# A change to a kernel

A Trainium2 kernel in Tile. Each change is traced through the code before it is run; then its result is given, and at the end why.

## The inputs

From the reference program:

~~~python
D_MODEL = 1024
BATCH = 1
SEQ = 128
DEPTH = 2
DEC_BATCH = 1
DEC_SEQ = 512
PAST_LEN = 256
GRID_W = 64
N_MIXERS = 2
N_GDN = (DEPTH + 1) // 2
N_HYENA = DEPTH // 2
GDN_HEADS = 8
GDN_DK = 128
GDN_DV = 128
GDN_QK_W = GDN_HEADS * GDN_DK
GDN_V_W = GDN_HEADS * GDN_DV
GDN_CONV_W = 2 * GDN_QK_W + GDN_V_W
GDN_IN_W = GDN_CONV_W + GDN_V_W + 4 * GDN_HEADS
GDN_CONV_K = 5
CHUNK = 64
HY_ORDER = 2
HY_CONV_K = 3
HY_EMB = 33
HY_BANDS = (HY_EMB - 1) // 2
HY_FILTER_HID = 64
HY_TARGET = 1e-2
HY_SHORT_PCT = 0.3
HY_LONG_PCT = 1.5
HY_MAX_DECAY = math.log(HY_TARGET) / HY_SHORT_PCT
HY_MIN_DECAY = math.log(HY_TARGET) / HY_LONG_PCT
D_FF = (8 * D_MODEL + 3 * 256 - 1) // (3 * 256) * 256
POS_BASE = 10000.0
EPS = 1e-6
kernel_name = 'hybrid_gdn_hyena_diffusion_step'
~~~

The reference program's inputs, by name, type and shape:

~~~text
x_prompt: float32 [1, 128, 1024]
x_sample: float32 [1, 512, 1024]
state_delta: float32 [1, 1, 2, 8, 128, 128]
c: float32 [1, 1024]
c_ctx: float32 [1024]
ada_w: float32 [2, 1024, 6144]
ada_b: float32 [2, 6144]
norm1_g: float32 [2, 1024]
norm2_g: float32 [2, 1024]
gdn_w_in: float32 [1, 1024, 4128]
gdn_conv: float32 [1, 5, 3072]
gdn_a_log: float32 [1, 2, 8]
gdn_dt_bias: float32 [1, 2, 8]
gdn_onorm: float32 [1, 128]
gdn_w_out: float32 [1, 1024, 1024]
hy_w_in: float32 [1, 1024, 3072]
hy_b_in: float32 [1, 3072]
hy_conv: float32 [1, 3, 3072]
hy_f_w1: float32 [1, 33, 64]
hy_f_b1: float32 [1, 64]
hy_f_w2: float32 [1, 64, 64]
hy_f_b2: float32 [1, 64]
hy_f_w3: float32 [1, 64, 4096]
hy_freq: float32 [1, 64]
hy_skip: float32 [1, 2, 1024]
hy_w_out: float32 [1, 1024, 1024]
hy_b_out: float32 [1, 1024]
ffn_w_gu: float32 [2, 1024, 5632]
ffn_w_down: float32 [2, 2816, 1024]
final_g: float32 [1024]
~~~

## The kernel

This version passes the check below. Parts that the changes do not touch are left out, as marked.

~~~python
import math
from contextlib import ExitStack
import numpy as np
import concourse.bass as bass
import concourse.tile as tile
from concourse import mybir
from concourse._compat import with_exitstack
from concourse.masks import make_identity
F32 = mybir.dt.float32
F32R = mybir.dt.float32r
I32 = mybir.dt.int32
AF = mybir.ActivationFunctionType
# ... lines 13 to 20 left out
NT = NTOK // 128
# ... lines 22 to 64 left out
HALVES = (slice(0, 320), slice(320, 640))
DIAG = 128 * 128 + 128
PIECES = (
    ((0, slice(0, 128), slice(0, 128)), (1, slice(128, 320), slice(128, 320))),
    ((1, slice(320, 640), slice(0, 320)),),
)
CONDS = ((0, slice(0, 128)), (1, slice(128, 640)))
def _bc(ap, axis, n):
    shape = list(ap.shape)
    return ap.unsqueeze(axis).broadcast_to(shape[:axis] + [n] + shape[axis:])
class _Kernel:
    def __init__(self, ctx, tc, I, O):
        self.ctx, self.tc, self.I, self.O = ctx, tc, I, O
        self.nc = nc = tc.nc
        self.V, self.A, self.G, self.PE = nc.vector, nc.scalar, nc.gpsimd, nc.tensor
    def pool(self, stack, name, bufs=1, space=None, side=None):
# ... lines 81 to 87 left out
        raw = self.wp.tile([128, 1024], F32, tag="raw", name="raw", bufs=RAWS)
# ... lines 89 to 93 left out
    def wsplit(self, v, parts=1):
        nk = v.shape[1]
        wh = self.wp.tile([128, 8, 128], F32R, tag="wh", name="wh", bufs=2)
        wl = self.wp.tile([128, 8, 128], F32R, tag="wl", name="wl", bufs=2)
        m = (nk + parts - 1) // parts
        for k in range(0, nk, m):
            ks = slice(k, min(k + m, nk))
            self.A.copy(wh[:, ks, :], v[:, ks])
# ... lines 102 to 106 left out
        wh, wl = w
# ... lines 108 to 116 left out
        wh, wl = w
# ... lines 118 to 129 left out
        live = [[g, n, a, b, 0] for g, n, a, b in streams]
# ... lines 131 to 139 left out
    def rsqrt(self, pool, out, x, tag):
        V = self.V
        t = pool.tile(list(x.shape), F32, tag=tag, name=tag)
        V.tensor_scalar(
            out=out.bitcast(I32), in0=x.bitcast(I32), scalar1=-0.5, scalar2=1597463007.0,
            op0=ALU.mult, op1=ALU.add,
        )
        for _ in range(3):
            V.tensor_mul(t, out, out)
            V.scalar_tensor_tensor(out=t, in0=t, scalar=-0.5, in1=x, op0=ALU.mult, op1=ALU.mult)
            V.scalar_tensor_tensor(out=out, in0=t, scalar=1.5, in1=out, op0=ALU.add, op1=ALU.mult)
# ... lines 151 to 162 left out
    def ada(self, layer, g, psp, tag, raws, rawtag, bufs, n):
        w, A, V, PE = self.I["ada_w"], self.A, self.V, self.PE
# ... lines 165 to 167 left out
                raw = raws.tile([128, n], F32, tag=rawtag, name="raw", bufs=bufs)
# ... lines 169 to 179 left out
        A.copy(msb, ps)
# ... lines 181 to 191 left out
    def norm_cols(self, layer, which):
# ... lines 193 to 195 left out
        self.V.scalar_tensor_tensor(
            out=a, in0=sc, scalar=1.0, in1=_bc(self.cols_a[:, base : base + 8], 1, 2),
            op0=ALU.add, op1=ALU.mult,
# ... lines 199 to 208 left out
    def rstd_columns(self, pool, psp, tag, acc):
# ... lines 210 to 214 left out
        self.V.tensor_scalar(out=ms, in0=ps[:, :NT], scalar1=1.0 / D, scalar2=EPS,
                             op0=ALU.mult, op1=ALU.add)
        rs = pool.tile([128, NT], F32, tag="rs", name="rs")
        self.rsqrt(pool, rs, ms, "rs_t")
        return rs
    def rstd(self, pool, psp, tag, acc):
        return self.rstd_rows(pool, psp, tag, self.rstd_columns(pool, psp, tag, acc))
    def rstd_rows(self, pool, psp, tag, rs, dtag="diag", dbufs=1):
        diag = pool.tile([128, NTOK + 2], F32, tag=dtag, name="diag", bufs=dbufs)
        diag = diag[:, :NTOK].rearrange("p (t i) -> p t i", t=NT)
        self.V.tensor_mul(diag, _bc(self.ident, 1, NT), _bc(rs, 2, 128))
        out = pool.tile([128, NTOK], F32, tag="rbc", name="rbc", bufs=1)
        for hf in range(2):
            p2 = psp.tile([128, 512], F32, tag=tag, name="ps_rb")
            sl = HALVES[hf]
            flat = diag.rearrange("p t i -> p (t i)")
            self.PE.matmul(p2[:, :320], self.ones, flat[:, sl], start=True, stop=True)
            self.A.copy(out[:, sl], p2[:, :320])
# ... lines 233 to 235 left out
    def norm_apply(self, pool, x, rb, a, b, res):
        A, V = self.A, self.V
        for k in range(KD):
# ... lines 239 to 241 left out
            for c, sl in CONDS:
                A.activation(xn[:, sl], xn[:, sl], AF.Identity,
                             bias=b[:, c, k : k + 1], scale=a[:, c, k : k + 1])
            A.copy(xh, xn)
            V.tensor_sub(xl, xn, xh)
            res.append((xh, xl))
            yield
    def fold(self, xh, xl, k, x, a, b):
        self.A.copy(xh[:, 0:2], b[:, :, k])
        self.V.tensor_sub(xl[:, 0:2], b[:, :, k], xh[:, 0:2])
        for c, sl in CONDS:
            o = slice(sl.start + 2, sl.stop + 2)
            self.A.activation(xh[:, o], x[:, sl], AF.Copy, scale=a[:, c, k : k + 1])
            self.V.scalar_tensor_tensor(out=xl[:, o], in0=x[:, sl], scalar=a[:, c, k : k + 1],
                                        in1=xh[:, o], op0=ALU.mult, op1=ALU.subtract)
        return xh, xl
    def split_x(self, k, src):
        xh, xl = [t[:, :NTOK] for t in self.slot(k)]
        for out, sl in self.tokens(src):
            self.A.copy(xh[:, out], src[:, sl])
# ... lines 262 to 264 left out
    def tokens(src):
        n = src.shape[1]
        if n == NTOK:
            return ((slice(0, NTOK), slice(0, NTOK)),)
        off = n - NTOK
        return ((slice(0, 128), slice(0, 128)), (slice(128, NTOK), slice(128 + off, n)))
    def out_gemm(self, pool, pu, src, xs, gate, x_old, ab, bias=None):
        V = self.V
# ... lines 273 to 275 left out
        for d in range(KD):
# ... lines 277 to 280 left out
            for hf in range(2):
# ... lines 282 to 284 left out
                for c, sl, pl in PIECES[hf]:
# ... lines 286 to 292 left out
                    V.scalar_tensor_tensor(out=xt[:, sl], in0=src_, scalar=g, in1=xo[:, sl],
                                           op0=ALU.mult, op1=ALU.add)
            self.sumsq(pool, acc, xt, d == 0)
            fs = [pool.tile([128, NTOK + 2], F32R, tag=f"f{c}{d}", name=f"f{c}{d}") for c in "hl"]
            fx.append(self.fold(*fs, d, xt, *ab))
            x.append(xt)
        return x, acc, fx
    def ffn(self, pool, pg, pu, layer, x, acc, xs, done):
        A, V, I = self.A, self.V, self.I
        rb = acc2 = None
        gate = self.mod[layer][:, :, 40:48]
        for f0, nf, slots in ((0, 8, range(8)), (8, 8, (8, 9, 10, 11, 0, 1, 2, 3)),
                              (16, 6, (12, 13, 8, 9, 10, 11))):
            hs = []
            for f in range(f0, f0 + nf):
# ... lines 308 to 316 left out
                for hf in range(2):
                    fs = (slice(0, 322), slice(322, 642))[hf]
# ... lines 319 to 321 left out
                    p2 = pu.tile([128, 512], F32, tag="u", name="ps_u")
                    self.gemm(p2[:, : 320 + o], wu, xs, fs)
                    prods.append((p1, p2))
                    if hf == 0 and rb is None:
                        rs = self.rstd_columns(pool, pu, "u", acc)
                if rb is None:
                    rb = self.rstd_rows(pool, pu, "u", rs)
                for hf in range(2):
                    sl = HALVES[hf]
                    o = 2 - 2 * hf
                    p1, p2 = prods[hf]
                    if hf == 0:
                        V.tensor_copy(bias[:, 0], p1[:, 0:2])
                        V.tensor_copy(bias[:, 1], p2[:, 0:2])
# ... lines 336 to 338 left out
                    V.tensor_mul(h, p2[:, o : 320 + o], rb[:, sl])
                    for c, _, pl in PIECES[hf]:
                        A.activation(sg[:, pl], sg[:, pl], AF.Silu, bias=bias[:, 0, c : c + 1])
                        V.scalar_tensor_tensor(out=h[:, pl], in0=h[:, pl], scalar=bias[:, 1, c : c + 1],
                                               in1=sg[:, pl], op0=ALU.add, op1=ALU.mult)
                    A.copy(hh[:, sl], h)
                    V.tensor_sub(hl[:, sl], h, hh[:, sl])
                hs.append((hh, hl))
            for d in range(KD):
                wd = self.wtile(I["ffn_w_down"][layer], f0 * 128, nf, d * 128)
                for hf in range(2):
                    p1 = pg.tile([128, 512], F32, tag="g", name="ps_d")
                    self.gemm(p1[:, :320], wd, hs, HALVES[hf], nk=nf)
                    for c, sl, pl in PIECES[hf]:
                        V.scalar_tensor_tensor(out=x[d][:, sl], in0=p1[:, pl],
                                               scalar=gate[:, c, d : d + 1], in1=x[d][:, sl],
                                               op0=ALU.mult, op1=ALU.add)
# ... lines 356 to 361 left out
    def start(self):
        nc, A, V, PE, I = self.nc, self.A, self.V, self.PE, self.I
# ... lines 364 to 366 left out
        self.pg = self.pool(ctx, "pg", 3, PSUM)
# ... lines 368 to 371 left out
        self.G.memset(self.ones, 1.0)
# ... lines 373 to 379 left out
        self.xp = self.pool(ctx, "xt")
        rows = lambda ap: ap.rearrange("(a b) -> a b", b=128)
        with ExitStack() as st:
# ... lines 383 to 393 left out
            for k in range(KD):
                ks = slice(k * 128, (k + 1) * 128)
# ... lines 396 to 399 left out
                xtok.append(xt)
# ... lines 401 to 406 left out
            self.G.memset(self.sc, 0.0)
# ... lines 408 to 411 left out
            def features(k):
# ... lines 413 to 418 left out
                A.copy(xk[:, :128], pc[:, :128])
                pos = _bc(rowt[:, k, :], 2, 64) if k < 4 else _bc(colt[:, k - 4, :], 1, 8)
                V.tensor_add(xk[:, 128:].rearrange("p (r c) -> p r c", r=8),
                             pl.rearrange("p (r c) -> p r c", r=8), pos)
                x.append(xk)
# ... lines 424 to 438 left out
            def modulation():
                yield from self.ada(0, 0, psp, "m", self.wp, "raw", RAWS, 1024)
                a, b = self.norm_cols(0, 0)
                rs = self.rstd_columns(p, psp, "m", acc)
                yield
                rb = self.rstd_rows(p, psp, "m", rs)
# ... lines 445 to 462 left out
    def sine(self, p, out, pss, bias, freq, n):
        V = self.V
# ... lines 465 to 471 left out
        for ps in pss:
            m = ps.shape[1]
            V.tensor_scalar(out=arg[:, c : c + m], in0=ps, scalar1=bias, scalar2=freq, op0=ALU.add,
                            op1=ALU.mult)
            c += m
        V.tensor_scalar(out=kf, in0=arg, scalar1=1.0 / (2 * math.pi), scalar2=magic,
                        op0=ALU.mult, op1=ALU.add)
        V.tensor_scalar(out=kf, in0=kf, scalar1=magic, scalar2=None, op0=ALU.subtract)
        for c in (c1, c2, c3):
            V.scalar_tensor_tensor(out=arg, in0=kf, scalar=-c, in1=arg, op0=ALU.mult, op1=ALU.add)
# ... lines 482 to 484 left out
    def filters(self, p, psp):
        nc, A, V, PE, I = self.nc, self.A, self.V, self.PE, self.I
# ... lines 487 to 500 left out
        halves = (slice(0, 512), slice(512, 1024))
        def load_w3(hf):
            w3 = self.wp.tile([128, 2, 512], F32, tag="raw", name="fw3", bufs=RAWS)
# ... lines 504 to 506 left out
        def load_win(hf):
            win = []
            for t in range(5):
                w = p.tile([128, 512], F32, tag=f"win{t}", name=f"win{t}")
                nc.sync.dma_start(w, I["k_win"][t * 128 : (t + 1) * 128, halves[hf]])
                win.append(w)
            return win
        def split(src, tag, shape, hi=None, lo=None):
            hi = p.tile(shape, F32R, tag=tag + "h", name=tag + "h") if hi is None else hi
            lo = p.tile(shape, F32R, tag=tag + "l", name=tag + "l") if lo is None else lo
            A.copy(hi, src)
# ... lines 518 to 524 left out
        for i in range(2):
            fm = self.wp.tile([128, 2, 2, 256], F32, tag="raw", name="fm", bufs=RAWS)
            nc.sync.dma_start(fm, I["k_fm"][2 * i : 2 * i + 2].rearrange("a (t p) j -> p a t j", p=128))
            fms.append(fm)
# ... lines 529 to 532 left out
        def layer(out, w, src, n, col):
            pss = []
            for sl in (slice(0, 512), slice(512, 640)):
                ps = psp.tile([128, 512], F32, tag="m", name="ps_h")[:n, : sl.stop - sl.start]
                self.sine_mm = PE.matmul(ps, w, src[:, sl], start=True, stop=True).ins
                pss.append(ps)
            return self.sine(p, out, pss, fv[:n, col : col + 1], fv[:n, 2:3], n)
# ... lines 540 to 547 left out
        for o, i in ((hnh, hsh), (hnl, hsl)):
            A.copy(o[0:64], i[0:64])
            self.neg = A.activation(o[64:128], i[64:128], AF.Copy, scale=-1.0).ins
# ... lines 551 to 553 left out
        def taps(n, s, cs, w3h, w3l, win):
# ... lines 555 to 559 left out
            for t in range(5):
                ts_ = slice(t * 128, (t + 1) * 128)
# ... lines 562 to 567 left out
                if s == 0 and t in (0, 4):
                    self.G.tensor_tensor(out=e[0:1], in0=e[0:1], in1=skip, op=ALU.add)
                if t < 4:
                    eh = p.tile([128, 512], F32R, tag="eh", name="eh", bufs=7)
                    el = p.tile([128, 512], F32R, tag="el", name="el", bufs=7)
                    tiles.append(split(e, "", None, eh, el))
                else:
                    tiles.append(e)
            return tiles
        def spectrum(n, s, cs, tiles):
# ... lines 578 to 580 left out
            A.copy(ho, pf)
            nc.sync.dma_start(self.h_ctx[n, :, s, cs], ho)
            pp = {}
            for par in range(2):
                for jt in range(2):
                    js = slice(jt * 128, (jt + 1) * 128)
# ... lines 587 to 594 left out
            for jt in range(2):
                es = p.tile([128, 512], F32, tag="es", name="es", bufs=1)
                A.copy(es, pp[jt, 0])
# ... lines 598 to 621 left out
    def gdn(self, xs):
        nc, A, V, G, PE, I = self.nc, self.A, self.V, self.G, self.PE, self.I
        W = I["gdn_w_in"][0]
        with ExitStack() as st:
# ... lines 626 to 641 left out
            self.o_dram = self.dp.tile([H, 128, NTOK], F32, tag="od", name="o_dram")
# ... lines 643 to 645 left out
            self.lt = []
            eyeb = _bc(_bc(self.eye64, 1, 2), 2, NT)
            for i in range(2):
                lt = p.tile([128, 2, NT, 2, 128], F32, tag=f"lt{i}", name="lt")
                G.memset(lt, 0.0)
                if i == 0:
                    z = lt.rearrange("p d t c i -> p (d t c i)")
                    n = self.bd_dram.shape[0]
                    for a, e in ((0, n // 256 * 128), (n // 256 * 128, n)):
                        m = (e - a) // 128
                        nc.sync.dma_start(self.bd_dram[a:e].rearrange("(p x) -> p x", p=128), z[:, :m])
# ... lines 657 to 662 stand in the diff
            self.bn = p.tile([128, 272], F32, tag="bn", name="bn")
            G.memset(self.bn, 0.0)
            hd = [{} for _ in range(H)]
            def all_adas():
                for layer, g in ((0, 1), (0, 2), (1, 0), (1, 1)):
                    yield from self.ada(layer, g, self.pd, "d", self.wp, "raw", RAWS, 1024)
            adas = all_adas()
            def some_adas(n):
                for _ in range(n):
                    next(adas, None)
                    yield
            os_ = []
            def finish(hs):
                for h in hs:
                    os_.append(self.gdn_finish(h, hd[h]))
                    yield
            for h in range(-3, H):
                ph = 0 if h < 0 else 1 if h < 5 else 2
                streams = []
                def add(name, stream, n, slots):
                    streams.append((EMIT.index(name), stream, n, *slots))
                if 0 <= h:
                    add("scan", self.gdn_scan(h, hd[h]), 30, PERIOD["scan"])
                if 1 <= h:
                    add("norm", self.gdn_norm(h - 1, hd[h - 1]), 4, PERIOD["norm"])
                if 0 <= h + 2 < H:
                    add("pre", self.gdn_pre(h + 2, hd[h + 2]), 14, PERIOD["pre"][ph])
                    add("query", self.gdn_query(h + 2, hd[h + 2]), 3, PERIOD["query"])
                if 0 <= h + 1 < H:
                    add("chunks", self.gdn_chunks(h + 1, hd[h + 1]), 11, PERIOD["chunks"][ph])
                if 0 <= h + 3 < H:
                    for i, t in zip(GEMM_ORDER, PERIOD["gemm"][ph]):
                        e = t + PERIOD["gemm_len"][ph]
                        n = 11 if i == 1 else 6
                        add("gemm", self.gdn_gemm(W, xs, h + 3, i, hd[h + 3]), 9, (t, e))
                        add("conv", self.gdn_conv(h + 3, i, hd[h + 3]), n, (e, e + n))
                for g, (hp, *slots) in enumerate(GATES):
                    if hp == h:
                        add("gate", self.gdn_gate(W, xs, g, hd[g]), 9, slots)
                n, *slots = LOADS[h + 3]
                if n:
                    add("loads", some_adas(n), n, slots)
                if h == H - 1:
                    add("finish", finish(range(H - 2)), H - 2, PERIOD["finish"])
# ... lines 707 to 717 left out
    def gates(self, xs, kg_small):
        nc, A, V, G, PE, I = self.nc, self.A, self.V, self.G, self.PE, self.I
# ... lines 720 to 735 left out
        for hf in range(2):
            ps = self.pg.tile([128, 512], F32, tag="g", name="ps_ab")
            self.gemm(ps[:, :320], w, xs, HALVES[hf])
            A.copy(abT[:, HALVES[hf]], ps[:, :320])
        ab = p.tile([128, NT, 32], F32, tag="o", name="ab", bufs=2)
        for t0, tn in ((0, 4), (4, 1)):
            ps = pm.tile([128, 512], F32, tag="m", name="ps_abt")
            for t in range(t0, t0 + tn):
                PE.transpose(ps[:, (t - t0) * 128 : (t - t0 + 1) * 128],
                             abT[:, t * 128 : (t + 1) * 128], self.ident)
            V.tensor_copy(ab[:, t0 : t0 + tn, :],
                          ps.rearrange("p (t c) -> p t c", t=4)[:, :tn, 96:128])
# ... lines 748 to 750 left out
        V.tensor_add(u, ab[:, :, 0:16], _bc(dtb, 1, NT))
        def softplus(out, x):
            t = mk("sp_t")
            V.scalar_tensor_tensor(out=t, in0=x, scalar=-1.0, in1=x, op0=ALU.mult, op1=ALU.max)
            A.activation(t, t, AF.Exp, scale=-1.0)
            A.activation(t, t, AF.Ln, bias=self.ones[:, 0:1])
            V.scalar_tensor_tensor(out=out, in0=x, scalar=0.0, in1=t, op0=ALU.max, op1=ALU.add)
# ... lines 758 to 760 left out
        V.tensor_scalar(out=nA, in0=nA, scalar1=-1.0, scalar2=None, op0=ALU.mult)
        V.tensor_mul(g, g, _bc(nA, 1, NT))
        lnb = mk("lnb")
        nb = mk("nb")
        V.tensor_scalar(out=nb, in0=ab[:, :, 16:32], scalar1=-1.0, scalar2=None, op0=ALU.mult)
        softplus(lnb, nb)
        flat = lambda t: t.rearrange("p t c -> p (t c)")
# ... lines 768 to 771 left out
        PE.matmul(ps[:, 80:160], blk, flat(g), start=True, stop=True)
        for c in range(2):
            PE.matmul(ps[:, 160 + 80 * c : 240 + 80 * c], sel[c], flat(g), start=True, stop=True)
# ... lines 775 to 777 left out
                          ps[:, d * 40 : d * 40 + 40].rearrange("p (t h) -> p t h", t=NT))
        off = mk("off")
        V.tensor_add(off, gc, lnb)
        V.tensor_scalar(out=off, in0=off, scalar1=-1.0, scalar2=None, op0=ALU.mult)
        kt = mk("kt_")
        V.tensor_add(flat(kt), flat(off), ps[:, 80:160])
        mp = lambda tag: p.tile(shp, F32, tag=tag, name=tag)
        self.kt0 = mp("kt0")
        A.activation(self.kt0, kt, AF.Exp)
        self.egl = p.tile([128, 2, NT, 16], F32, tag="egl", name="egl")
# ... lines 788 to 803 stand in the diff
                PE.matmul(px, blk, r.rearrange("p h i -> p (h i)"), start=True, stop=True)
                xx = p.tile([128, 8, 64], F32, tag="ktok", name="xx", bufs=4)
                V.tensor_add(xx, px.rearrange("p (h i) -> p h i", h=8),
                             _bc(off[:, t, d * 8 : d * 8 + 8], 2, 64))
                V.tensor_add(xx, xx, _bc(negm[:, d, :], 1, 8))
                A.activation(xx, xx, AF.Exp)
                nc.sync.dma_start(self.X[:, :, d, t, :].rearrange("h p i -> p h i"), xx)
    def gdn_gemm(self, W, xs, h, i, hd):
        p = self.gp
        w = self.wtile(W, 0, KD, i * D + h * 128, 2)
        xp = p.tile([128, 648], F32, tag="xp", name="xp", bufs=2)
        for z in (slice(0, 2), slice(130, 134), slice(646, 648)):
            self.G.memset(xp[:, z], 0.0)
        for hf in range(2):
            ps = self.pg.tile([128, 512], F32, tag="g", name="ps_p")
            yield from self.gemm_parts(ps[:, :320], w, xs, HALVES[hf], per=6)
            for c, sl, pl in PIECES[hf]:
                o = 2 + 4 * c
                self.A.copy(xp[:, sl.start + o : sl.stop + o], ps[:, pl])
        hd["xp", i] = xp
    def gdn_conv(self, h, i, hd):
        A, V, p = self.A, self.V, self.gp
        xp = hd.pop(("xp", i))
        acc = p.tile([128, 644], F32, tag="cacc", name="cacc", bufs=2)
        ft = i * 8 + h
        for k in range(5):
            wc = self.cols_b[:, k * 24 + ft : k * 24 + ft + 1]
            if k == 0:
                A.activation(acc, xp[:, 0:644], AF.Copy, scale=wc)
            else:
                for c in range(0, 644, 644):
                    e = c + 644
                    V.scalar_tensor_tensor(out=acc[:, c:e], in0=xp[:, k + c : k + e], scalar=wc,
                                           in1=acc[:, c:e], op0=ALU.mult, op1=ALU.add)
# ... lines 838 to 847 left out
    def gdn_squares(self, src, ss, names, keep=None):
        A, p = self.A, self.gp
        for t0, tn in ((0, 4), (4, 1)):
            ps = self.pg.tile([128, 512], F32, tag="g", name=names)
            for t in range(t0, t0 + tn):
                self.PE.transpose(ps[:, (t - t0) * 128 : (t - t0 + 1) * 128], src(t), self.ident)
            if keep is not None:
                A.copy(keep[:, t0 : t0 + tn, :], ps.rearrange("p (t d) -> p t d", t=4)[:, :tn, :])
            for t in range(t0, t0 + tn):
                j = p.tile([128, 128], F32, tag="junk", name="junk")
                A.activation(j, ps[:, (t - t0) * 128 : (t - t0 + 1) * 128], AF.Square,
                             accum_out=ss[:, t : t + 1])
            yield
    def gdn_keys(self, h, hd):
        V, p, kc = self.V, self.gp, hd["kc"]
        xr = hd["X"] = p.tile([128, 2, NT, 64], F32, tag="X", name="X", bufs=1)
        self.nc.sync.dma_start(xr, self.X[h])
        yield
        ktok = hd["ktok"] = p.tile([128, NT, 128], F32, tag="ktok", name="ktok", bufs=4)
        sse = p.tile([128, NT], F32, tag="ss", name="ss", bufs=2)
        yield from self.gdn_squares(lambda t: kc[:, t * 128 : (t + 1) * 128], sse, "ps_kt", ktok)
        V.tensor_scalar(out=sse, in0=sse, scalar1=EPS, scalar2=None, op0=ALU.add)
        r = p.tile([128, NT], F32, tag="rr", name="rr", bufs=2)
        self.rsqrt(p, r, sse, "rr_t")
        rinv = hd["rinv"] = p.tile([128, NT], F32, tag="rinv", name="rinv", bufs=4)
# ... lines 873 to 880 stand in the diff
    def gdn_query(self, h, hd):
        V, p, qk = self.V, self.gp, hd["qk"]
        ss = p.tile([128, NT], F32, tag="ss", name="ss", bufs=2)
        yield from self.gdn_squares(lambda t: qk[:, t, 64:192], ss, "ps_qt")
        pw = self.pg.tile([128, 512], F32, tag="g", name="ps_sw")
        self.PE.matmul(pw[:, :NT], self.swap, ss, start=True, stop=True)
        eq = hd["eq"] = p.tile([128, NT], F32, tag="eq", name="eq", bufs=4)
        V.tensor_scalar(out=eq, in0=pw[:, :NT], scalar1=EPS, scalar2=128 * EPS, op0=ALU.add,
                        op1=ALU.mult)
    def gdn_pre(self, h, hd):
        nc, A, V, G, PE = self.nc, self.A, self.V, self.G, self.PE
        p = self.gp
        kc, qc = hd["kc"], hd.pop("qc")
        qk = hd["qk"] = p.tile([128, NT, 256], F32, tag="qk", name="qk", bufs=3)
# ... lines 895 to 898 left out
        A.copy(kv, kc.rearrange("p (t c i) -> p t c i", t=NT, c=2))
# ... lines 900 to 902 left out
        for t0, tn in TS:
            pf = self.pg.tile([128, 512], F32, tag="g", name="ps_kk")
            for t in range(t0, t0 + tn):
                cs = slice((t - t0) * 128, (t - t0 + 1) * 128)
# ... lines 907 to 910 left out
            pv = pf.rearrange("p (t s i) -> p t s i", t=4, s=2)[:, :tn]
            for d in range(2):
                V.tensor_mul(fa[:, d, t0 : t0 + tn], pv, _bc(xr[:, d, t0 : t0 + tn, :], 2, 2))
        yield
        ft = self.ft_dram[h % 2]
        for c in range(2):
            rs = slice(64 * c, 64 * c + 64)
            nc.scalar.dma_start(
                ft.rearrange("(n x) -> n x", n=2 * NT)[:, c * 4160 : c * 4160 + 4096]
                .rearrange("n (j i) -> j n i", i=64),
                fa[rs, :, :, 0, :].rearrange("p d t i -> p (d t) i"))
# ... lines 922 to 930 left out
        V.tensor_scalar(out=bv[0:40], in0=ln[0:40], scalar1=-1.0, scalar2=None, op0=ALU.mult)
        V.tensor_scalar(out=bv[64:104], in0=ln[64:104].rearrange("p j i -> p i j"), scalar1=-1.0,
                        scalar2=None, op0=ALU.mult)
        V.tensor_copy(zz[:n, 1:464:66], bn[:n, 1:240:34])
        yield
        for b in (2, 4, 8):
# ... lines 937 to 945 left out
            for x, y, o in ((u, z1, t3), (z0, t3, zo)):
                if b == 2:
                    q = [pr[:n, i * 16 : i * 16 + 16].rearrange("p (m r c) -> p m r c", m=4, r=2)
                         for i in range(2)]
                    for k in range(2):
                        V.tensor_mul(q[k], _bc(x[:, :, :, k], 3, 2), _bc(y[:, :, k, :], 2, 2))
# ... lines 952 to 954 left out
                for i in range(m):
                    q = pr[:n, : b ** 3].rearrange("p (r c k) -> p r c k", r=b, c=b)
                    V.tensor_mul(q, _bc(x[:, i], 2, b), _bc(y[:, i].rearrange("p k c -> p c k"), 1, b))
                    V.tensor_reduce(out=o[:, i], in_=q, axis=AX.X, op=ALU.add)
# ... lines 959 to 977 left out
        hd.update(fa=fa, tm=tm, tt=tt)
    def gdn_chunks(self, h, hd):
        nc, A, V, G, PE = self.nc, self.A, self.V, self.G, self.PE
        p, pm, ident = self.gp, self.pm, self.ident
        lt = self.lt[h % 2]
        fa, tm, tt, rinv, vt = hd["fa"], hd["tm"], hd["tt"], hd["rinv"], hd["vt"]
        for d in range(2):
            pc = pm.tile([128, 512], F32, tag="m", name="ps_c")
            for t in range(NT):
                for c in range(2):
                    rs = slice(64 * c, 64 * c + 64)
                    PE.matmul(pc[rs, t * 64 : t * 64 + 64], fa[rs, d, t, 0, :],
                              tm[rs, d, t, 64 * c : 64 * c + 64], start=True, stop=True)
# ... lines 991 to 996 left out
            V.tensor_mul(tm[:, d].rearrange("p t (c i) -> p t c i", c=2), _bc(view(pc), 2, 2),
                         _bc(self.lmask[:, d], 1, NT))
            for c in range(2):
                rs = slice(64 * c, 64 * c + 64)
                A.copy(tt[rs, d, :, 64 - 64 * c : 128 - 64 * c], view(pa)[rs])
            yield
        y = fa.rearrange("p d t s i -> p d t (s i)")
        for k in range(3):
            cur = y if k else tt
            for ds, ts in ((slice(0, 1), slice(0, 4)), (slice(1, 2), slice(0, 4)),
                           (slice(0, 2), slice(4, 5))):
# ... lines 1008 to 1011 left out
                        PE.matmul(ps[:, n : n + 128], tm[:, d, t, :], cur[:, d, t, :],
                                  start=True, stop=True)
                        n += 128
                pick = lambda x: (x[:, ds.start, ts] if ds.stop - ds.start == 1 else x[:, ds, ts.start])
                pv = ps[:, :n].rearrange("p (t i) -> p t i", i=128)
                if k < 2:
                    V.tensor_sub(pick(y), pick(tt), pv)
                else:
                    for c in range(2):
# ... lines 1021 to 1034 stand in the diff
        nc, A, V, PE = self.nc, self.A, self.V, self.PE
# ... lines 1036 to 1041 stand in the diff
        for d in range(2):
            s = p.tile([128, 128], F32, tag=f"s1{d}", name="s", bufs=2)
            nc.sync.dma_start(s, self.I["state_delta"][0, 0, d, h])
            state[1, d] = s
        steps = []
        for i in range(8):
            steps.append([(1, 0, 2 + i), (1, 1, 9 - i)])
            if i < 2:
                steps.append([(0, 0, i), (0, 1, 1 - i)])
        for pair in steps:
# ... lines 1052 to 1058 stand in the diff
                              start=True, stop=True)
# ... lines 1060 to 1094 stand in the diff
                s2 = p.tile([128, 128], F32, tag=f"s{seq}{d}", name="s", bufs=2)
                if (seq, d) in state:
                    V.scalar_tensor_tensor(out=s2, in0=state[seq, d], scalar=self.egl[:, c, t, x : x + 1],
                                           in1=p3, op0=ALU.mult, op1=ALU.add)
                else:
                    V.tensor_copy(s2, p3)
                state[seq, d] = s2
            yield
        for d in range(2):
            nc.sync.dma_start(self.O[2][0, 0, d, h], state[0, d])
        hd["o"] = o
    def gdn_norm(self, h, hd):
        A, V, PE, p = self.A, self.V, self.PE, self.gp
        o = hd["o"]
        m = p.tile([128, NT], F32, tag="om", name="om", bufs=2)
        V.scalar_tensor_tensor(out=m, in0=hd["oss"], scalar=1.0 / 128, in1=hd["eq"], op0=ALU.mult,
                               op1=ALU.add)
        f = p.tile([128, NT], F32, tag="of", name="of", bufs=2)
        self.rsqrt(p, f, m, "of_t")
        yield
        for t in range(NT):
            A.activation(o[:, t, :], o[:, t, :], AF.Copy, scale=f[:, t : t + 1])
        oT = p.tile([128, NTOK], F32, tag="oT", name="oT")
        for t0, tn in ((0, 4), (4, 1)):
            ps = self.pm.tile([128, 512], F32, tag="m", name="ps_oT")
            for t in range(t0, t0 + tn):
                PE.transpose(ps[:, (t - t0) * 128 : (t - t0 + 1) * 128], o[:, t, :], self.ident)
            pv = ps.rearrange("p (t c i) -> p t c i", t=4, c=2)[:, :tn]
            ov = oT.rearrange("p (t c i) -> p t c i", t=NT, c=2)[:, t0 : t0 + tn]
            for c in range(2):
                A.activation(ov[:, :, 1 - c, :], pv[:, :, c, :], AF.Copy, scale=self.onorm[:, 0:1])
            yield
        hd["done"] = hd.get("gate", False)
# ... lines 1128 to 1138 left out
        A, p = self.A, self.gp
# ... lines 1140 to 1148 left out
    def gdn_finish(self, h, hd):
        o = hd.get("oT")
        if o is None:
            o = self.gp.tile([128, NTOK], F32, tag="qk", name="og", bufs=3)
# ... lines 1153 to 1156 left out
    def hyena(self, xs, acc):
        nc, A, V, G, PE, I = self.nc, self.A, self.V, self.G, self.PE, self.I
        with ExitStack() as st:
            p = self.hp = self.pool(st, "hy")
            self.pc = self.pool(st, "pc", 5, PSUM)
            cf = self.wp.tile([128, 2, 2, 256], F32, tag="raw", name="cf", bufs=RAWS)
# ... lines 1163 to 1165 left out
            A.copy(cfh, cf)
# ... lines 1167 to 1174 left out
            V.tensor_scalar(out=nbin, in0=self.cols_c[:, 72:96], scalar1=-1.0, scalar2=None, op0=ALU.mult)
# ... lines 1176 to 1188 left out
            def splits():
                for k in range(6):
                    zs.append(self.split_x(k, fin[k]))
                    yield
            def norm():
                rs = self.rstd_columns(p, self.pc, "c", acc)
                yield
                self.hy_rb = self.rstd_rows(p, self.pc, "c", rs, "u", 10)
# ... lines 1197 to 1207 left out
    def hy_project(self, xs, g, i, parts, norm=None):
        us = parts[i] = []
        pss = []
        for ct in range(2):
            w = self.wtile(self.I["hy_w_in"][0], 0, KD, (i * 8 + g * 2 + ct) * 128)
            for hf in range(2):
                ps = self.pg.tile([128, 512], F32, tag="g", name="ps_hp")
                pss.append(ps)
                yield from self.gemm_parts(ps[:, : 322 - 2 * hf], w, xs, (slice(0, 322), slice(322, 642))[hf])
                if norm is not None and len(pss) in (2, 3):
                    next(norm, None)
                if norm is not None and len(pss) == 3:
                    us.append(self.hy_conv(i * 8 + g * 2, pss[0:2]))
            if ct == 1 or norm is None:
                us.append(self.hy_conv(i * 8 + g * 2 + ct, pss[2 * ct :]))
    def hy_conv(self, ft, pss):
        A, V, p = self.A, self.V, self.hp
        wsum, nbin = self.hy_v
        xp = p.tile([128, 644], F32, tag="xp", name="xp", bufs=2)
        tap = [self.cols_c[:, k * 24 + ft : k * 24 + ft + 1] for k in range(3)]
        for hf, ps in enumerate(pss):
            o = 2 - 2 * hf
            if hf == 0:
                bw = p.tile([128, 2], F32, tag="bw", name="bw", bufs=2)
                V.tensor_scalar(out=bw, in0=ps[:, 0:2], scalar1=self.cols_c[:, 72 + ft : 73 + ft],
                                scalar2=wsum[:, ft : ft + 1], op0=ALU.add, op1=ALU.mult)
                for c, pads in ((0, slice(0, 130, 129)), (1, slice(130, 644, 513))):
                    A.activation(xp[:, pads], ps[:, c : c + 1].broadcast_to([128, 2]), AF.Identity,
                                 scale=-1.0, bias=nbin[:, ft : ft + 1])
# ... lines 1237 to 1241 left out
        for c, sl in ((0, slice(0, 130)), (1, slice(130, 642))):
            A.activation(u[:, sl], xp[:, sl], AF.Identity, scale=tap[0], bias=bw[:, c : c + 1])
        for k in (1, 2):
            V.scalar_tensor_tensor(out=u, in0=xp[:, k : k + 642], scalar=tap[k], in1=u,
                                   op0=ALU.mult, op1=ALU.add)
        return u
    def hy_order(self, g, n, z, parts, out):
        nc, A, V, G, PE, p, pc = self.nc, self.A, self.V, self.G, self.PE, self.hp, self.pc
        cfh, cfl, cc = self.hy_c
        ident = self.ident
        gs = slice(g * 256, g * 256 + 256)
        pms = []
        for ct in range(2):
# ... lines 1255 to 1257 left out
            G.tensor_tensor(out=f[:, 0, :], in0=a, in1=b, op=ALU.add)
            G.tensor_tensor(out=f[:, 1, :], in0=a, in1=b, op=ALU.subtract)
            pms.append(f)
# ... lines 1261 to 1263 left out
        for it in range(2):
# ... lines 1265 to 1271 left out
            A.copy(h_, ps)
            V.tensor_sub(l_, ps, h_)
            ph.append(h_)
            pl.append(l_)
            yield
        ys = []
        for jt in range(2):
# ... lines 1279 to 1281 left out
            js = slice(jt * 128, jt * 128 + 128)
            ab = []
            for m in range(2):
# ... lines 1285 to 1290 left out
                ab.append(ps)
# ... lines 1292 to 1304 left out
            for t, nm in ((t1, "ya"), (t3, "yb")):
                yh, yl = mk(nm + "h", 2, F32R), mk(nm + "l", 2, F32R)
                A.copy(yh, t)
                V.tensor_sub(yl, t, yh)
                yy.append((yh, yl))
            ys.append(yy)
# ... lines 1311 to 1314 left out
        A.copy(zc, pz[:, :256])
# ... lines 1316 to 1331 left out
        for ct in range(2):
            cs = slice(ct * 128, ct * 128 + 128)
            fin = n == 1
            zo = p.tile([128, 642], F32, tag="zfin" if fin else "u", name="zo", bufs=8 if fin else 10)
            pv = pc.tile([128, 512], F32, tag="c", name="ps_g")
            for gi in range(2):
                c = 0
                for m in range(2):
                    e = gi if m == 0 else 1 - gi
                    for jt in range(2):
                        yh, yl = ys[jt][m]
                        for a_, b_ in ((yh, cfh), (yl, cfh), (yh, cfl)):
                            PE.matmul(pv[:, gi * 256 : gi * 256 + 256], a_[:, e, cs], b_[:, m, jt, :],
# ... lines 1345 to 1348 left out
            A.copy(g1, pv[:, 0:256])
            y = p.tile([128, 512], F32, tag="y", name="y", bufs=1)
            V.tensor_add(y[:, 0:512:2], g1, pv[:, 256:512])
            V.tensor_sub(y[:, 511::-2], g1, pv[:, 256:512])
# ... lines 1353 to 1358 left out
            out.append(zo)
        return out
    def run(self):
        nc, A, V, PE, I = self.nc, self.A, self.V, self.PE, self.I
        xs = self.start()
        os_ = self.gdn(xs)
        with ExitStack() as st:
# ... lines 1366 to 1376 left out
            def done(d):
                nc.sync.dma_start(self.x_dram[1][d], x[d])
                xs.append(self.fold(*self.slot(d), d, x[d], *ab))
            acc = self.ffn(p, self.pg, pu, 0, x, acc, fx, done)
        zs = self.hyena(xs, acc)
        with ExitStack() as st:
# ... lines 1383 to 1387 left out
            def done(d):
                V.tensor_scalar(out=x[d], in0=x[d], scalar1=self.cols_b[:, 120 + d : 121 + d],
                                scalar2=None, op0=ALU.mult)
                if d % 4 < 3:
                    return
                for t in range(NT):
# ... lines 1394 to 1397 left out
                    if d == 3:
                        y = p.tile([128, NTOK + 2], F32, tag=f"fh{t}", name="yt")[:, :512]
                        A.copy(y, ps)
                        yt.append(y)
                    else:
                        last.append(ps)
            acc = self.ffn(p, self.pg, pu, 1, x, acc, fx, done)
            rs = self.rstd_columns(p, self.pg, "g", acc)
            for t in range(NT):
                dst = self.O[0][0] if t == 0 else self.O[1][0, (t - 1) * 128 : t * 128, :]
                V.tensor_scalar(out=yt[t], in0=yt[t], scalar1=rs[:, t : t + 1], scalar2=None, op0=ALU.mult)
                nc.sync.dma_start(dst[:, 0:512], yt[t])
                y = p.tile([128, NTOK + 2], F32, tag=f"fl{t}", name="yb")[:, :512]
                A.activation(y, last[t], AF.Copy, scale=rs[:, t : t + 1])
# ... lines 1412 to 1415 left out
def _tables():
# ... lines 1417 to 1428 left out
    for seq, idx in ((NLAT, order), (NCTX, np.arange(NCTX))):
        t = (np.arange(seq, dtype=f32) * f32(1.0 / (seq - 1)))[:, None]
        w = f32(2.0 * math.pi / seq) * np.arange(seq, dtype=f32)[:, None]
# ... lines 1432 to 1434 left out
        zs.append(z[idx].T)
        wins.append(np.exp((-t * deltas[None, :]).astype(f64)).astype(f32)[idx])
# ... lines 1437 to 1453 left out
    same = hf[:, None] == hf[None, :]
# ... lines 1455 to 1459 left out
    cols += [np.where(x, 0.0, -1e30) for x in incl]
    K["k_gate"] = np.concatenate([np.asarray(c, dtype=f32) for c in cols], axis=1)
    q, qi = n // 16, n[None, :] // 16
    own = hf[:, None] == hf[None, :]
    cols = [own & (q[:, None] > qi), own & (q[:, None] < qi)]
    cols += [r[:, None] == i[None, :], n[:, None] == (n[None, :] + 64) % 128]
    K["k_gdn"] = np.concatenate([np.asarray(c, dtype=f32) for c in cols], axis=1)
    return {k: np.ascontiguousarray(v, dtype=f32) for k, v in K.items()}
_OUTS = [((1, NCTX, D), "float32"), ((1, NLAT, D), "float32"), ((1, 1, 2, H, 128, 128), "float32")]
# ... lines 1469 to 1475 stand in the diff
        arrays[f"in_{name}_dram"] = a
        I[name] = nc.dram_tensor(f"in_{name}_dram", a.shape, mybir.dt.from_np(a.dtype),
                                 kind="ExternalInput").ap()
    for i, (shape, dtype) in enumerate(_OUTS):
        O.append(nc.dram_tensor(f"out_{i}_dram", shape, mybir.dt.from_np(np.dtype(dtype)),
                                kind="ExternalOutput").ap())
    with tile.TileContext(nc) as tc:
        kernel_body(tc, I, O)
    r = _run(nc, [arrays], core_ids=[0])
    return tuple(r.results[0][f"out_{i}_dram"] for i in range(len(_OUTS)))
~~~

## The check

Each version is built for the chip and then run in the instruction-level simulator with its race detector on. The run must end, and the outputs must be finite and agree with the reference within bounds. A version can fail by a data race, a semaphore race, a deadlock, NaN or inf, wrong values, a read of memory that it has not written, or a refusal by the build. The simulator fills memory that was never written with NaN and refuses most reads of bytes that still belong to an earlier tile. Tile gives a tile its slot at its first write; tiles of one tag take their slots in the order in which the code first writes them, while other ready work may be reordered; a deadlock over slots is found when the kernel is built.

## Change 1, to the kernel above

~~~diff
--- before.py
+++ after.py
@@ -657,6 +657,15 @@
                 V.tensor_copy(lt[64:128, :, :, 0, 64:128], eyeb[64:128])
                 V.tensor_copy(lt[0:64, :, :, 1, 0:64], eyeb[0:64])
                 self.lt.append(lt)
+            self.vyz, self.kts = [], []
+            for i in range(2):
+                vyz = p.tile([128, NT, 2, 128], F32, tag=f"vyz{i}", name="vyz")
+                G.memset(vyz, 0.0)
+                self.vyz.append(vyz)
+            for i in range(5):
+                kt = p.tile([128, 2, 2, NT], F32, tag=f"kt{i}", name="kt")
+                G.memset(kt, 1.0)
+                self.kts.append(kt)
             self.zz = p.tile([128, 528], F32, tag="zz", name="zz")
             G.memset(self.zz, 0.0)
             G.memset(self.zz[:, 0:496:33], 1.0)
@@ -788,16 +797,19 @@
         A.activation(self.egl.rearrange("p c t x -> p (c t x)"), ps[:, 160:320], AF.Exp)
         e = mk("e_")
         A.activation(e, gc, AF.Exp)
-        self.ne = mp("ne")
-        V.tensor_scalar(out=self.ne, in0=e, scalar1=-1.0, scalar2=None, op0=ALU.mult)
+        self.sy = p.tile([128, 2, NT, 16], F32, tag="sy", name="sy")
+        for c in range(2):
+            rs = slice(64 * c, 64 * c + 64)
+            V.tensor_scalar(out=self.sy[rs, c], in0=e[rs], scalar1=-1.0, scalar2=None, op0=ALU.mult)
         ps2 = pm.tile([128, 512], F32, tag="m", name="ps_sw")
         PE.matmul(ps2[:, :80], swap, flat(e), start=True, stop=True)
-        self.esw = mp("esw")
-        V.tensor_copy(flat(self.esw), ps2[:, :80])
+        for c in range(2):
+            ro = slice(64 - 64 * c, 128 - 64 * c)
+            V.tensor_copy(flat(self.sy[ro, c]), ps2[ro, :80])
         self.X = self.dp.tile([H, 128, 2, NT, 64], F32, tag="Xd", name="X_dram")
         for t in range(NT):
             for d in range(2):
-                r = p.tile([128, 8, 64], F32, tag="vy", name="r", bufs=2)
+                r = p.tile([128, 8, 64], F32, tag=f"od{d}", name="r")
                 G.tensor_tensor(out=r, in0=_bc(g[:, t, d * 8 : d * 8 + 8], 2, 64),
                                 in1=_bc(tric[:, d, :], 1, 8), op=ALU.mult)
                 px = pm.tile([128, 512], F32, tag="m", name="ps_x")
@@ -873,8 +885,11 @@
         V.tensor_mul(rinv, r, sse)
         r2 = p.tile([128, NT], F32, tag="r2", name="r2", bufs=2)
         V.tensor_mul(r2, r, r)
-        kt = hd["kt"] = p.tile([128, 2, NT], F32, tag="kt", name="kt", bufs=5)
-        V.tensor_mul(kt, self.kt0.rearrange("p t (d h) -> p d t h", d=2)[:, :, :, h], _bc(r2, 1, 2))
+        kt = hd["kt"] = self.kts[h % 5]
+        for c in range(2):
+            rs = slice(64 * c, 64 * c + 64)
+            V.tensor_mul(kt[rs, c], self.kt0.rearrange("p t (d h) -> p d t h", d=2)[rs, :, :, h],
+                         _bc(r2[rs], 1, 2))
         yield
         for d in range(2):
             self.G.tensor_tensor(out=xr[:, d], in0=xr[:, d], in1=_bc(r2, 2, 64), op=ALU.mult)
@@ -1021,14 +1036,17 @@
                         rs = slice(64 * c, 64 * c + 64)
                         V.tensor_sub(pick(lt[:, :, :, c, :])[rs], pick(tt)[rs], pv[rs])
                 yield
-        vy = p.tile([128, NT, 128], F32, tag="vy", name="vy", bufs=2)
+        vy = self.vyz[h % 2]
         for t0, tn in ((0, 4), (4, 1)):
             pv = pm.tile([128, 512], F32, tag="m", name="ps_vt")
             for t in range(t0, t0 + tn):
                 PE.transpose(pv[:, (t - t0) * 128 : (t - t0 + 1) * 128],
                              vt[:, t * 128 : (t + 1) * 128], ident)
-            V.tensor_mul(vy[:, t0 : t0 + tn, :], pv.rearrange("p (t d) -> p t d", t=4)[:, :tn, :],
-                         _bc(rinv[:, t0 : t0 + tn], 2, 128))
+            for c in range(2):
+                rs = slice(64 * c, 64 * c + 64)
+                V.tensor_mul(vy[rs, t0 : t0 + tn, c, :],
+                             pv.rearrange("p (t d) -> p t d", t=4)[rs, :tn, :],
+                             _bc(rinv[rs, t0 : t0 + tn], 2, 128))
         yield
         hd["vy"] = vy
     def gdn_scan(self, h, hd):
@@ -1036,6 +1054,7 @@
         p, qk, ktok, vy, kt = self.gp, hd["qk"], hd["ktok"], hd["vy"], hd["kt"]
         lt = self.lt[h % 2]
         o = p.tile([128, NT, 128], F32, tag="o", name="o", bufs=2)
+        od = [p.tile([128, NT, 2, 128], F32, tag=f"od{d}", name="od") for d in range(2)]
         oss = hd["oss"] = p.tile([128, NT], F32, tag="oss", name="oss", bufs=2)
         seen = {}
         state = {}
@@ -1052,7 +1071,7 @@
             pair = [(seq, d, ch // 2, ch % 2, slice(64 * (ch % 2), 64 * (ch % 2) + 64),
                      slice(64 - 64 * (ch % 2), 128 - 64 * (ch % 2))) for seq, d, ch in pair]
             pss = [self.psc.tile([128, 512], F32, tag=f"s{d}", name="ps_s") for d in range(2)]
-            ys, ws = [None] * 2, []
+            ys = [None] * 2
             if (pair[0][0], 0) in state:
                 for seq, d, t, c, rs, ro in pair:
                     PE.matmul(pss[d][:, 0:128], qk[:, t, c * 128 : c * 128 + 128], state[seq, d],
@@ -1060,35 +1079,34 @@
                 for seq, d, t, c, rs, ro in pair:
                     x = 8 * d + h
                     y = ys[d] = p.tile([128, 128], F32, tag=f"y{d}", name="y", bufs=1)
-                    V.scalar_tensor_tensor(out=y[rs], in0=pss[d][rs, 0:128], scalar=self.ne[rs, t, x : x + 1],
-                                           in1=vy[rs, t, :], op0=ALU.mult, op1=ALU.add)
-                    A.activation(y[ro], pss[d][ro, 0:128], AF.Copy, scale=self.esw[ro, t, x : x + 1])
+                    V.scalar_tensor_tensor(out=y, in0=pss[d][:, 0:128], scalar=self.sy[:, c, t, x : x + 1],
+                                           in1=vy[:, t, c, :], op0=ALU.mult, op1=ALU.add)
                 yield
             for seq, d, t, c, rs, ro in pair:
                 p2 = pss[d][:, 128:256]
                 if ys[d] is not None:
                     PE.matmul(p2, lt[:, d, t, c, :], ys[d], start=True, stop=True)
                 else:
-                    PE.matmul(p2, lt[rs, d, t, c, :], vy[rs, t, :], start=True, stop=True)
+                    PE.matmul(p2, lt[rs, d, t, c, :], vy[rs, t, c, :], start=True, stop=True)
             for seq, d, t, c, rs, ro in pair:
-                w = p.tile([128, 128], F32, tag=f"w{d}", name="w", bufs=1)
-                ws.append(w)
-                p2 = pss[d][:, 128:256]
-                A.activation(w[rs], p2[rs], AF.Copy, scale=kt[rs, d, t : t + 1])
-                if (t, c) in seen:
-                    V.tensor_add(o[ro, t, :], o[ro, t, :], p2[ro])
-                else:
-                    A.copy(o[ro, t, :], p2[ro])
+                A.activation(od[d][:, t, c, :], pss[d][:, 128:256], AF.Copy,
+                             scale=kt[:, c, d, t : t + 1])
                 seen[t, c] = seen.get((t, c), 0) + 1
             yield
+            for seq, d, t, c, rs, ro in pair:
+                if seen[t, c] == 2:
+                    seen[t, c] += 1
+                    self.G.tensor_tensor(out=o[ro, t, :], in0=od[0][ro, t, c, :],
+                                         in1=od[1][ro, t, c, :], op=ALU.add)
             for t in {x[2] for x in pair}:
-                if seen.get((t, 0), 0) + seen.get((t, 1), 0) == 4:
+                if seen.get((t, 0), 0) + seen.get((t, 1), 0) == 6:
+                    seen[t, 0] += 1
                     j = p.tile([128, 128], F32, tag="junk", name="junk")
                     A.activation(j, o[:, t, :], AF.Square, accum_out=oss[:, t : t + 1])
             if pair[0][:4] == (1, 0, 4, 1):
                 break
             for seq, d, t, c, rs, ro in pair:
-                PE.matmul(pss[d][:, 256:384], ktok[rs, t, :], ws[d][rs], start=True, stop=True)
+                PE.matmul(pss[d][:, 256:384], ktok[rs, t, :], od[d][rs, t, c, :], start=True, stop=True)
             for seq, d, t, c, rs, ro in pair:
                 x = 8 * d + h
                 p3 = pss[d][:, 256:384]
@@ -1469,7 +1487,8 @@
 def kernel(**inputs):
     import concourse.bacc as _bacc
     from concourse.bass_utils import run_bass_kernel_spmd as _run
-    nc = _bacc.Bacc("TRN2", target_bir_lowering=False, num_devices=1)
+    nc = _bacc.Bacc("TRN2", target_bir_lowering=False, num_devices=1,
+                    dynamic_dma_scratch_size=256)
     arrays, I, O = {}, {}, []
     for name, a in list(inputs.items()) + list(_tables().items()):
         a = np.ascontiguousarray(a)
~~~

### Trace

1. Hunks, in order.
- `gdn`: two `vyz` tiles [128,5,2,128] zeroed; five `kt` tiles [128,2,2,5] filled with 1.0; all in the pool `p`.
- `gates`: `ne` and `esw` merge into `self.sy` [128,2,5,16]; `r` moves from tag `vy` to tags `od0`/`od1`.
- `gdn_keys`: `kt` becomes `self.kts[h % 5]`, written in partition halves.
- `gdn_chunks`: `vy` becomes `self.vyz[h % 2]`, written in halves.
- `gdn_scan`: `od` tiles, tags `od0`/`od1`, [128,5,2,128]; the `y` build is one Vector instruction; `w` and the adds into `o` are replaced by an Act write to `od` and a GpSimd sum; `seen` thresholds change.
- `kernel`: `dynamic_dma_scratch_size=256`.

2. Does `sy` hold every row before it is read? For c=0, `rs` is 0:64 and `self.sy[rs, c]` takes -e there; `ro = slice(64 - 64 * c, 128 - 64 * c)` is 64:128 and takes `ps2[ro, :80]`. For c=1 the halves exchange. All 128 rows of both c are written. `flat` receives [64,5,16] and makes [64,80], matching `ps2[ro, :80]`. Each copy reads and writes the same partitions with one PSUM input and an fp32 SBUF output, legal for Vector. The values are those the old `ne[rs]` and `esw[ro]` gave.

3. The new `y`: `in0=pss[d][:, 0:128]`, scalar `self.sy[:, c, t, x : x + 1]` of [128,1], `in1=vy[:, t, c, :]`. One tensor comes from PSUM, the other from SBUF, so the one-PSUM-tensor limit that the Trainium skill states for Vector is kept. On `rs` the result is -e*ps+vy as before. On `ro` it is esw*ps plus `vy[ro, t, c]`; that must be zero.

4. Is it zero? `G.memset(vyz, 0.0)` covers the tile, and `gdn_chunks` writes only `vy[rs, t0 : t0 + tn, c, :]`, with rs the half of c. The opposite half is never written afterwards, so it stays zero through all heads. Operand shapes are [64,tn,128], with `rinv[rs, ...]` broadcast to match; tn is 4 then 1.

5. Reuse of `vyz`: in trip h, scan h reads `vyz[h % 2]` and chunks h+1 writes `vyz[(h+1) % 2]`. Scan h-1, the previous reader of that tile, was written out wholly in trip h-1. With h=0, chunks 1 writes slot 1, chunks 0 having written slot 0 at h=-1. In the middle, h=4, chunks 5 writes slot 1 after scan 3. At h=7 there are no chunks. The accesses lie on one tile each, so Tile orders the write after the reads.

6. `kts`: `kt[rs, c]` is [64,2,5]; the `kt0` view `[rs, :, :, h]` is [64,2,5]; `_bc(r2[rs], 1, 2)` is [64,2,5]. Rows `ro` of c keep 1.0. The scan scales by `kt[:, c, d, t : t + 1]`, so `od[rs]` equals the old `w[rs]` and `od[ro]` equals p2 unscaled. Head h+5 returns to the same tile; its `gdn_keys` runs three trips ahead of the scan, so it falls in trip h+2, after scan h was emitted.

7. Is `od` ever read unwritten? Sequence 1 visits d0 chunk 2+i and d1 chunk 9-i. For i=0..3 each (t,c) is met first: seen 1. At i=4 the pair is chunks 6 (t3,c0) and 5 (t2,c1); both reach 2, with d1 chunk 6 written at i=3 and d0 chunk 5 also at i=3. Sequence 0: step 0 visits chunks 0 and 1, step 1 visits 1 and 0, so both reach 2. One pair never names the same (t,c) twice, as 2+i=9-i has no integer solution. Thus both `od[0]` and `od[1]` slices are written whenever the GpSimd sum reads them.

8. The threshold: each completed (t,c) goes 2 to 3, so a finished t sums to 6. For t=0 after sequence 0 step 1: 3+3. For t3 and t2 at i=4: 3+1 each; at i=5 chunks 7 and 4 complete them: 6. At i=6 chunks 8 and 3, then i=7 chunks 9 and 2 complete t4 and t1, before the break at `(1, 0, 4, 1)`. An unfinished tile gives at most 3+1, and `seen[t, 0] += 1` makes 7 afterwards. All five columns of `oss` are written once, each after both `ro` halves of `o[:, t]`.

9. The sum: GpSimd reads and writes only SBUF, same partitions on all three operands. Its PSUM prohibition does not bite. Addition order differs at most by commutation. Act reads `o` from the same tile, an ordered cross-engine dependency.

10. State matmul: `ktok[rs, t, :]` with `od[d][rs, t, c, :]`, both starting at the same partition, contraction 64, as with `w`. The no-state branch uses `lt[rs]` with `vy[rs, t, c, :]`, also 64 rows.

11. Slots with bufs 1: can `od` wait on itself? `r` tiles are read only by one `PE.matmul(px, ...)` each, so od0 frees for the next t. Scan h's `od` is last read inside scan h; `gdn_norm` reads `o`, not `od`. Scan h+1 writes `od` later in code, so no earlier instruction depends on that later slot. `o` now gets its first write later, at the fourth step, by GpSimd; two slots hold h and h-1, and norm h-2 ended in trip h-1. No cycle appears in the printed lines.

12. Space per partition: added vyz 2*5120=10240, od 2*5120=10240; kt 5*80 against 5*40, +200; sy 640 replaces 2*320. Removed vy 2*2560=5120 and w 2*512=1024. Net +14536 bytes. The scratch the Trainium skill gives as 16 KiB, if cut to 256, returns 16128, a margin of 1592 before padding; padding each small kt to a 32-byte multiple makes 96 against 64, slightly less growth. The full total cannot be formed from the printed lines.

13. Does the tiny scratch starve a DMA? Printed DMAs are issued by `nc.sync` and `nc.scalar`, which the Trainium skill calls hardware-generated with no SBUF ring. No GpSimd DMA is printed; the loaders left out remain unseen.

14. Yields: the scan's count and positions are unchanged. PSUM columns 0:128, 128:256, 256:384 remain separate and are tracked per bank.

15. The riskiest new access is the full-height scale and sum over `od`, which depends on rows never rewritten; `G.memset(kt, 1.0)` and `G.memset(vyz, 0.0)` close it. The scratch size leaves a small build risk. A pass is forecast.

Verdict before the run: it passes the check (chance of passing: 87 in 100).

### Result

The version deadlocked.

~~~text
DeadlockException: Deadlock detected!
Tile kt_1527 (needed by I-1528, InstMemset from kernel.py::667) is waiting for a slot of tag 'kt0' of pool 'gdn' (bufs=1); all of that tag's slots are held by kt0_1405.
Tile ps_s_2790 (needed by I-2792, InstMatmult from kernel.py::1090) is waiting for a slot of tag 's0' of pool 'psc' (bufs=1); all of that tag's slots are held by ps_s_2698.
Tile ps_s_2791 (needed by I-2793, InstMatmult from kernel.py::1090) is waiting for a slot of tag 's1' of pool 'psc' (bufs=1); all of that tag's slots are held by ps_s_2699.
Tile X_3699 (needed by I-3700, InstDMACopy from kernel.py::876) is waiting for a slot of tag 'X' (without tag= or offset=, a tile's tag is its name) of pool 'gdn' (bufs=1); all of that tag's slots are held by X_3003.
Tile qk_3444 (needed by I-3447, InstTensorCopy from kernel.py::914) is waiting for a slot of tag 'qk' (without tag= or offset=, a tile's tag is its name) of pool 'gdn' (bufs=3); all of that tag's slots are held by qk_1867, qk_2234, qk_2746.
Tile ps_qt_3196 (needed by I-3197, InstMatmult from kernel.py::865) is waiting for a slot of tag 'g' of pool 'pg' (bufs=3); all of that tag's slots are held by ps_kt_3019, ps_kt_3062, ps_qt_3170.
Tile wh_3630 (needed by I-3632, InstTensorCopy from kernel.py::101) is waiting for a slot of tag 'wh' (without tag= or offset=, a tile's tag is its name) of pool 'w' (bufs=2); all of that tag's slots are held by wh_3202, wh_3402.
Tile xp_3636 (needed by I-3637, InstMemset from kernel.py::828) is waiting for a slot of tag 'xp' (without tag= or offset=, a tile's tag is its name) of pool 'gdn' (bufs=2); all of that tag's slots are held by xp_3208, xp_3408.
Tile raw_4801 (needed by I-4802, InstDMACopy from kernel.py::90) is waiting for a slot of tag 'raw' (without tag= or offset=, a tile's tag is its name) of pool 'w' (bufs=5); all of that tag's slots are held by raw_3628, raw_3906, raw_4098, raw_4332, raw_4609.
[cut]
~~~

## Trying a fix

The first line of the message says that `kt_1527`, needed by the memset at line 667, waits for tag `kt0` of pool `gdn` with bufs=1, held by `kt0_1405`. The change names its five tiles with `tag=f"kt{i}"`, so i=0 gives `kt0`. In `gates`, `self.kt0 = mp("kt0")` calls `p.tile(shp, F32, tag=tag, name=tag)` and takes the same tag. That tile is read by `gdn_keys` for every head, so its slot is released only after head 7. The new tile must be filled before `gdn_keys` of head 0 may write it and before scan 0 reads `kt[:, c, d, t : t + 1]`. Scan 0 thus stalls, and the `s0`, `s1`, `X`, `qk` and later waits follow; the list is cut. The repair can be a tag that no other live tile carries. Renaming the new tiles leaves `gates` alone. Tags `vyz0` and `vyz1` meet no printed namesake; `od0` and `od1` are shared with the short-lived `r` only.

~~~diff
--- before.py
+++ after.py
@@ -664,5 +664,5 @@
                 self.vyz.append(vyz)
             for i in range(5):
-                kt = p.tile([128, 2, 2, NT], F32, tag=f"kt{i}", name="kt")
+                kt = p.tile([128, 2, 2, NT], F32, tag=f"ktz{i}", name="ktz")
                 G.memset(kt, 1.0)
                 self.kts.append(kt)
~~~

With tags `ktz0` to `ktz4` each long-lived tile has its own slot, so the memset at line 667 no longer waits for `kt0_1405`, and the waits behind it should clear. The separate slot adds at most 96 bytes per partition against the 1592 of step 12, itself an estimate before padding. The remaining risks are the space total, which cannot be formed from the printed lines, and a tag in a left-out line. Both look small. Chance of passing: 88 in 100.

The patched version passed the check.

The pass confirms that the memset's slot wait was the fault, and the patch cures it. It takes nothing from the change and keeps every hunk; no hunk was tested alone, and the patched version was not run on a chip. The forecast's "adds at most 96 bytes" is already inside step 12's count of five slots, so it does not come off the 1592 again. Renaming the tile in `gates` would serve too.

## Why change 1 failed

Tiles of one tag in one pool share its slots, and a tile that needs a held slot waits until the holder's last use is done. Here a reader of the holder, `V.tensor_mul(kt[rs, c], self.kt0...` in head 0, also writes the waiting tile and must follow its memset, so the wait closes on itself. Before the change the key tile had `tag="kt"` with bufs=5, which nothing else printed used.

On a chip. The build stops while the instructions are being ordered, so no program exists and nothing reaches a chip.

The trace in hindsight. Step 11 is where it failed. It examined slot sharing only for `od`, `r` and `o`, then concluded "No cycle appears in the printed lines". Step 1 had listed "five `kt` tiles" without their tag, and step 6 followed their data, assuming each had its own slot. The helper `mp = lambda tag: p.tile(shp, F32, tag=tag, name=tag)` is printed, so the clash could be read from the code. Step 11 did treat the tags of the gates tile `r` as shared with the scan's `od`, so `gates` and `gdn` were already being taken as one pool. Step 15's forecast of a pass is false for the same reason: it judges `G.memset(kt, 1.0)` only by the values it supplies, and that memset is the blocked instruction. The counts of steps 7 and 8 recount correctly, and so does step 12 for the patched version, where each `kt` has its own slot: 14536 bytes net, 1592 margin. In the failing version one of the five shared the 320-byte slot of `self.kt0`, so step 12 counts one 80-byte slot too many there. The small scratch that steps 12, 13 and 15 worried about does no harm in the check, since the patched version keeps it and passes.

To carry over. When a change adds tiles with a formatted tag, write out every tag it generates and compare it with all tags of the same pool, including those passed through helpers such as `mp`. If the tiles of one tag that are live together outnumber its slots, check whether any remaining use of a holder depends on the waiting tile.
